# A change to a kernel

A Trainium2 kernel in raw Bass. Each change is traced through the code before it is run; then its result is given, and at the end why.

## The inputs

From the reference program:

~~~python
D_MODEL = 1024
BATCH = 1
SEQ = 1024
DEPTH = 1
GRID_W = 64
CTX_LEN = 256
RET_HEADS = 4
RET_DV = D_MODEL // (2 * RET_HEADS)
RET_DK = RET_DV // 2
HG_HEADS = 4
HG_DV = D_MODEL // (2 * HG_HEADS)
HG_DK = HG_DV
RET_QK_W = RET_HEADS * RET_DK
RET_V_W = RET_HEADS * RET_DV
HG_K_W = HG_HEADS * HG_DK
HG_V_W = HG_HEADS * HG_DV
PROJ_WIDTHS = (RET_QK_W, RET_QK_W, RET_V_W, RET_V_W, HG_K_W, HG_K_W, HG_K_W, HG_V_W, HG_V_W)
PROJ_W = sum(PROJ_WIDTHS)
CHUNK = 64
ROPE_BASE = 10000.0
EPS = 1e-6
N_EXPERTS = 32
TOP_K = 4
D_FF = D_MODEL
SWIGLU_LIMIT = 7.0
SWIGLU_ALPHA = 1.702
MOE_BLOCK = 128
kernel_name = "hybrid_retention_hgrn2_moe_dit"
_drawn_inputs = setup_inputs
def setup_inputs(seed: int = 0) -> dict:
    key = jax.random.key(seed)
    ks = jax.random.split(key, 20)
    f32 = jnp.float32
    sd = D_MODEL ** -0.5
    nrm = lambda k, s: jax.random.normal(k, s, f32)
    return {
        "x": nrm(ks[0], (BATCH, SEQ, D_MODEL)),
        "c": nrm(ks[1], (BATCH, D_MODEL)),
        "ctx": nrm(ks[2], (BATCH, CTX_LEN, D_MODEL)),
        "c_ctx": nrm(ks[3], (D_MODEL,)),
        "w_ada": nrm(ks[4], (DEPTH, D_MODEL, 6 * D_MODEL)) * sd,
        "b_ada": nrm(ks[5], (DEPTH, 6 * D_MODEL)) * 0.02,
        "norm_mix_w": 1.0 + 0.02 * nrm(ks[6], (DEPTH, D_MODEL)),
        "norm_ffn_w": 1.0 + 0.02 * nrm(ks[7], (DEPTH, D_MODEL)),
        "w_in": nrm(ks[8], (DEPTH, D_MODEL, PROJ_W)) * sd,
        "w_out": nrm(ks[9], (DEPTH, D_MODEL, D_MODEL)) * sd,
        "hg_lb": nrm(ks[10], (DEPTH + 1, 2, HG_K_W)) * 0.5,
        "hg_norm_w": 1.0 + 0.02 * nrm(ks[11], (DEPTH, HG_DV)),
        "router_w": nrm(ks[12], (DEPTH, D_MODEL, N_EXPERTS)) * sd,
        "router_b": nrm(ks[13], (DEPTH, N_EXPERTS)) * 0.01,
        "w1": nrm(ks[14], (DEPTH, N_EXPERTS, D_MODEL, 2 * D_FF)) * sd,
        "b1": nrm(ks[15], (DEPTH, N_EXPERTS, 2 * D_FF)) * 0.02,
        "w2": nrm(ks[16], (DEPTH, N_EXPERTS, D_FF, D_MODEL)) * (D_FF ** -0.5),
        "b2": nrm(ks[17], (DEPTH, N_EXPERTS, D_MODEL)) * 0.02,
        "norm_final_w": 1.0 + 0.02 * nrm(ks[18], (D_MODEL,)),
    }
def setup_inputs(seed=0):
    import zlib
    import numpy as np
    out = dict(_drawn_inputs(seed))
    spreads = {}
    factors = {'hg_lb': 2.714,
     'hg_norm_w': 2.982,
     'router_b': 2.855,
     'b1': 6.587,
     'b2': 8.0,
     'norm_final_w': 2.874}
    for name, (base, spread) in spreads.items():
        noise = np.random.default_rng([zlib.crc32(name.encode()), seed]).standard_normal(out[name].shape)
        drawn = base * np.exp(spread * noise) if base else spread * noise
        out[name] = jnp.asarray(drawn.astype(out[name].dtype))
    for name, factor in factors.items():
        out[name] = (out[name] * factor).astype(out[name].dtype)
    return out
~~~

## The kernel

This version passes the check below. Parts that the changes do not touch are left out, as marked.

~~~python
from contextlib import ExitStack
from itertools import accumulate
import numpy as np
import concourse.bass as bass
from concourse import mybir
F32 = mybir.dt.float32
F32R = mybir.dt.float32r
U32 = mybir.dt.uint32
I32 = mybir.dt.int32
ALU = mybir.AluOpType
ACT = mybir.ActivationFunctionType
AX = mybir.AxisListType
# ... lines 13 to 16 left out
CT, LT = CTX // P, SEQ // P
NT = CT + LT
N = CTX + SEQ
HEADS = 4
# ... lines 21 to 23 left out
NE = 32
# ... lines 25 to 28 left out
PARTS = SEQ // CAP
UNITS = NE + TOPK * SEQ // CAP
SLOTS = 4
WSLOT = 2048
PIECES, RING = 12, 4
# ... lines 34 to 83 left out
class Machine:
# ... lines 85 to 92 left out
    def ps(self, name, shape=(P, 512), dt=F32):
# ... lines 94 to 106 left out
def modulate(nc, m, dram, keep):
    with ExitStack() as ctx:
# ... lines 109 to 124 left out
        tp = [t.ps(f"tp{i}") for i in range(TURNS)]
        pa = t.ps("pa")
        pr = [t.ps(f"pr{i}") for i in range(4)]
# ... lines 128 to 292 left out
def hgrn2(nc, m, dram, keep):
    with ExitStack() as ctx:
        t = Machine(nc, ctx).stage(keep)
        HT = LT // 2
        HALF_TILE = LEVELS[0]
        HN = HT * P
        NL = len(LEVELS)
        DIFF = 8 * (NL - 1)
        NF, FB = len(FINE), 2 * FINE[0]
# ... lines 302 to 316 left out
        aheadB = [at("h_aheadB0", HT * STEP, B_at + 12 * HN, F32)]
        assert B_at + 12 * HN + 4 * HT * STEP <= keep["rqk_at"] + 4 * NT * HEADS * P
# ... lines 319 to 334 left out
        aheadB.append(t.sb("h_aheadB1", [P, HT * STEP]))
# ... lines 336 to 338 left out
        picked = t.sb("h_picked", [P, NF, FB])
# ... lines 340 to 345 left out
        power = t.sb("h_power", [P, HT])
# ... lines 347 to 364 left out
        pj = [t.ps(f"h_pj{i}") for i in range(2)]
        ps = [t.ps(f"h_ps{i}") for i in range(4)]
        po = t.ps("h_po")
        tb = [t.ps("h_tb"), po]
        ups = ps + tb
# ... lines 370 to 372 left out
        picked st_ready o_done squared mean_ready root_ready o_ready early_high early_low rows_done rows_taken""".split()
        S = {x: t.sem("h_" + x) for x in names}
# ... lines 375 to 418 left out
        def gate_bank(x):
            return ps[x % 4] if x < LT else pj[x % 2]
# ... lines 421 to 491 left out
        def _(pe):
            def values(x, which):
                tok = slice(x * P, (x + 1) * P)
                out = ps[x % 4]
# ... lines 496 to 525 left out
            def queries(h, j):
                turned_products(h, 6 + j, 2, CTX + j * 512, CTX + (j + 1) * 512).then_inc(S["q_done"], 1)
# ... lines 528 to 569 left out
                    c = 4 * g + i
                    tt = pe.transpose(tb[n % 2][:, i * P:(i + 1) * P], kdec[d][:, c * P:(c + 1) * P], ident[:])
                tt.then_inc(S["turned"], 1)
            def updates(h):
                pe.wait_ge(S["picked"], 2 * LT * h)
                pe.wait_ge(S["val_in"], 16 * (h + 1))
                if h == 0:
                    pe.wait_ge(S["g_copied"], LT)
                for n in range(6):
                    d, g = divmod(n, 3)
                    pe.wait_ge(S["ktok_ready"], 6 * h + n + 1)
                    for i in range(min(4, NT - 4 * g)):
                        c = 4 * g + i
                        mm = pe.matmul(ups[n][:, i * P:(i + 1) * P], ktok[d][:, c, :], val[:, c, :], start=True, stop=True)
                    mm.then_inc(S["u_done"], 1)
            def scores(h, j):
                half, i = divmod(j, HT)
                out = ps[j % 4]
                if j >= 4:
                    pe.wait_ge(S["picked"], 2 * (LT * h + j - 3))
                elif j == 0:
                    pe.wait_ge(S["states"], 2 * (LT + 1) * h + LT + 1)
                elif j == 3:
                    pe.wait_ge(S["states"], 2 * (LT + 1) * (h + 1))
                if i == 0:
                    pe.wait_ge(S["lev_ready"], 2 * h + half + 1)
                pe.matmul(out[:, 0:P], wk[:, NL, i * P:(i + 1) * P], q[:, j * P:(j + 1) * P], start=True, stop=True)
                for l, hl in enumerate(LEVELS[:2]):
                    for a in range(0, P, 2 * hl):
                        for key_at, query_at in ((a, a + hl), (a + hl, a)):
                            pe.matmul(out[key_at:key_at + hl, query_at:query_at + hl], wk[:, l, i * P + key_at:i * P + key_at + hl],
                                      wq[:, l, i * P + query_at:i * P + query_at + hl], start=True, stop=True)
                for r in range(NF):
                    for a in range(0, P, FB):
                        c = slice(i * P + a, i * P + a + FB)
                        mm = pe.matmul(out[a:a + FB, P + r * FB:P + (r + 1) * FB], wk[:, r + 2, c], wq[:, r + 2, c], start=True, stop=True)
                mm.then_inc(S["s_done"], 1)
            def output(h, j):
                n = LT * h + j
                if j == 0:
                    pe.wait_ge(S["dec_ready"], 6 * h + 6)
                    pe.wait_ge(S["states"], 2 * (LT + 1) * (h + 1))
                pe.wait_ge(S["picked"], 2 * n + 1)
                pe.wait_ge(S["st_ready"], n + 1)
                if j == HT:
                    pe.wait_ge(S["o_ready"], LT * h + HT)
                at = slice((j % HT) * P, (j % HT + 1) * P)
                pe.matmul(po[:, at], st[j % 2][:], val[:, CT + j, :], start=True, stop=False)
                for d in range(2):
                    pe.matmul(po[:, at], qdec[d][:, j * P:(j + 1) * P], state[d][:, j, :], start=False, stop=False)
                for a in range(0, P, FB):
                    b = slice(a, a + FB)
                    mm = pe.matmul(po[b, at], near[j % 2][b, :], val[b, CT + j, :], start=False, stop=True)
                mm.then_inc(S["o_done"], 1)
            def keep_warm(bank, n):
                for _ in range(n):
                    pe.matmul(bank[:, 0:P], ident[:], ident[:], start=True, stop=True)
            values(0, (0, 1))
            values(1, (0, 1))
            values(0, (2,))
            values(1, (2,))
            for x in range(2, NT):
                values(x, (0, 1, 2))
            for i in range(6):
                gates_of_keys(0, i)
            queries(0, 0)
            queries(0, 1)
            for x in range(6):
                output_gates(x)
            turn_keys(0, 0)
            turn_keys(0, 1)
            for n in range(2, 6):
                output_gates(4 + n)
                turn_keys(0, n)
            output_gates(10)
            output_gates(11)
            updates(0)
            for x in range(12, 2 * LT):
                output_gates(x)
            for h in range(HEADS):
# ... lines 650 to 688 stand in the diff
                        gates_of_keys(h + 2, 0)
                        gates_of_keys(h + 2, 1)
                    else:
                        pe.wait_ge(S["q_ready"], 2 * HEADS - 1)
                        keep_warm(pj[0], 30)
                        for x in range(EARLY_FIRST):
                            early_rows(x)
        @block.scalar
        def _(act):
            def high_rows(x):
                j = 0 if x < 2 else 1 if x < 6 else 2
                tok = slice(x * P, (x + 1) * P)
                act.wait_ge(keep["u_ready"], KT * (j + 1))
                act.activation(uhi[:, :, tok], uT[:, :, tok], ACT.Copy).then_inc(S["u_high"], 1)
            def high_values(half):
                act.wait_ge(keep["hv_w_in"][half], 16)
                act.activation(vhi[half][:], slots[2 + half][:], ACT.Copy).then_inc(S["vw_high"], 1)
            def high_chunk(n):
                act.wait_ge(w_in[n % 2], 16 * (n // 2 + 1))
                act.activation(Whi[n % 2], W[n % 2], ACT.Copy).then_inc(S["cw_high"], 1)
            def high_gates(pair):
                act.wait_ge(gw_in[pair], 16)
                act.activation(g_hi[pair][:], g_raw[pair][:], ACT.Copy).then_inc(S["gw_high"], 1)
            def high_early(half):
                act.wait_ge(keep["p_w_in"][half], 16)
                act.wait_ge(S["u_done"], 6 * HEADS)
                act.activation(early_hi[half][:], slots[half][:], ACT.Copy).then_inc(S["early_high"], 1)
            def value(x):
                act.wait_ge(S["v_done"], x + 1)
                if x >= 4:
                    act.wait_ge(v_out[x % 4], 16 * (x // 4))
                act.activation(vout[x % 4][:], ps[x % 4][:], ACT.Copy).then_inc(S["v_copied"], 1)
            def output_gate(x):
                act.wait_ge(S["g_done"], x + 1)
                if x >= 2:
                    act.wait_ge(g_out[x % 2], 16 * (x // 2))
                act.activation(gout[x % 2][:], gate_bank(x)[:, 0:PAIR], ACT.Copy).then_inc(S["g_copied"], 1)
            def copy_z(h, i):
                d, j = divmod(i, 3)
                a, z = RNG[j]
                act.wait_ge(S["z_done"], 6 * h + i + 1)
                if j < 2 and h:
                    act.wait_ge(S["lev_ready"], 2 * h - 1)
                elif h >= 2:
                    act.wait_ge(S["lev_ready"], 2 * h - 2)
                to = keyA[d][:, a:z] if j < 2 else keyB[h % 2][d][:]
                act.activation(to, pj[i % 2][:, 0:z - a], ACT.Copy).then_inc(S["z_copied"], 1)
            def logs(h):
                for d in range(2):
                    act.wait_ge(S["z_copied"], 6 * h + 3 * d + 3)
                    for x, _ in key_pieces(h, d):
                        act.activation(x, x, ACT.Sigmoid).then_inc(S["z_sig"], 1)
                if h:
                    act.wait_ge(S["lev_sub"], DIFF * (h - 1) + DIFF // 2)
                if h == 1:
                    gates_out(act, 2 * LT)
                for d in range(2):
                    act.wait_ge(S["z_sig"], 4 * h + 2 * d + 2)
                    for (x, _), (to, _), (ahead, _) in zip(key_pieces(h, d), cum_pieces(h), ahead_pieces(h)):
                        act.activation(ahead[:, :, 1:STEP] if d else to, tiles(x) if d else x, ACT.Ln, scale=bound[:, h, d, 1:2], bias=bound[:, h, d, 0:1]).then_inc(S["logf"], 1)
            def key_decays(h):
                act.wait_ge(S["cumulated"], 6 * h + 3)
                act.wait_ge(S["u_done"], 6 * h)
                for x, part in cum_pieces(h):
                    for i, to in enumerate(range(part.start, part.stop, P)):
                        k = act.activation(kdec[0][:, to:to + P], tiles(x)[:, i], ACT.Exp, scale=-1.0, bias=tiles(x)[:, i, P - 1:P])
                k.then_inc(S["exped"], 1)
                act.wait_ge(S["cumulated"], 6 * h + 6)
                act.wait_ge(S["gate_part"], h)
                for x, part in ahead_pieces(h):
                    act.activation(tiles(kdec[1][:, part]), x[:, :, 0:P], ACT.Exp).then_inc(S["exped"], 1)
            def query_decays(h):
                act.wait_ge(S["o_done"], LT * h)
                for half in range(2):
                    act.activation(qdec[0][:, half * HN:(half + 1) * HN], latent_cum(h, half), ACT.Exp).then_inc(S["exped"], 1)
                for half in range(2):
                    x = ahead_pieces(h)[half][0] if half else ahead_pieces(h)[half][0][:, CT:]
                    for i in range(HT):
                        k = act.activation(tiles(qdec[1])[:, half * HT + i], x[:, i, 0:P], ACT.Exp, scale=-1.0, bias=x[:, i, P:STEP])
                k.then_inc(S["exped"], 1)
# ... lines 769 to 801 left out
            def first_level(h, half):
                act.wait_ge(S["s_done"], LT * h + half * HT)
# ... lines 804 to 810 left out
                for i in range(HT):
                    mf, mb = fwd[:, i, 0, HALF_TILE - 1:HALF_TILE], bwd[:, i, 1, 0:1]
                    act.activation(k4[:, i, 0], fwd[:, i, 0], ACT.Exp, scale=-1.0, bias=mf)
                    k = act.activation(k4[:, i, 1], bwd[:, i, 1], ACT.Exp, bias=middle[:, h % 2, 1, half * HT + i:half * HT + i + 1])
                k.then_inc(S["lev_exp"], 1)
                for i in range(HT):
                    mf, mb = fwd[:, i, 0, HALF_TILE - 1:HALF_TILE], bwd[:, i, 1, 0:1]
                    act.activation(q4[:, i, 0], bwd[:, i, 0], ACT.Exp, scale=-1.0, bias=mb)
                    k = act.activation(q4[:, i, 1], fwd[:, i, 1], ACT.Exp, bias=middle[:, h % 2, 0, half * HT + i:half * HT + i + 1])
                k.then_inc(S["lev_exp"], 1)
            def levels(h, half, which):
                for l in which:
                    if l == 0:
                        first_level(h, half)
                        continue
                    act.wait_ge(S["lev_sub"], DIFF * h + half * DIFF // 2 + 4 * l)
                    for x in (wk, wq):
                        act.activation(x[:, l, :], x[:, l, :], ACT.Exp).then_inc(S["lev_exp"], 1)
            def roots(h, half):
                act.wait_ge(S["o_done"], LT * h + (half + 1) * HT)
                act.wait_ge(S["o_ready"], LT * h)
                for j in range(half * HT, half * HT + HT):
                    if h or j:
                        act.wait_ge(S["squared"], LT * h + j)
                    act.activation(sq[:], po[:, (j % HT) * P:(j % HT + 1) * P], ACT.Square, accum_out=ms[:, j:j + 1]).then_inc(S["squared"], 1)
            high_values(0)
            high_rows(0)
            high_values(1)
            high_rows(1)
            for x in range(NT):
                if x + 2 < NT:
                    high_rows(x + 2)
                if x == 3:
                    high_chunk(0)
                elif x == 4:
                    high_chunk(1)
                elif x == 5:
                    high_gates(0)
                value(x)
            for i in range(6):
                copy_z(0, i)
                if i == 4:
                    high_chunk(2)
            act.wait_ge(S["bounds"], 3)
            logs(0)
            query_sig(0, 0)
            query_sig(0, 1)
            output_gate(0)
            key_decays(0)
            output_gate(1)
            output_gate(2)
            query_decays(0)
            totals(0)
            output_gate(3)
            output_gate(4)
            high_gates(1)
            output_gate(5)
            turned_keys(0, 0)
            turned_keys(0, 1)
            for n in range(2, 6):
                output_gate(4 + n)
                turned_keys(0, n)
                levels(0, 0, (n - 2,))
            for x in range(10, 2 * LT):
                output_gate(x)
                if x < 12:
                    levels(0, 0, ((4,), (5, 6))[x - 10])
            high_chunk(3)
            gate_sig(0)
            for h in range(HEADS):
                more = h + 1 < HEADS
                if more:
                    high_chunk(3 * h + 4)
                    for i in range(2):
                        copy_z(h + 1, i)
                else:
                    for x in range(EARLY_FIRST):
                        early_rows(x)
                for l in range(NL):
                    levels(h, 1, (l,))
                    if l == 3:
                        roots(h, 0)
                    if more and l in (0, 1, 3, 5):
# ... lines 894 to 902 stand in the diff
                    early_rows(EARLY - 1)
                roots(h, 1)
                if more:
                    query_sig(h + 1, 1)
                    if h + 2 < HEADS:
                        high_chunk(3 * h + 6)
                    query_decays(h + 1)
                    totals(h + 1)
                    for n in range(6):
                        turned_keys(h + 1, n)
                        levels(h + 1, 0, ((), (0,), (), (1,), (), (2,))[n])
                    if h + 2 == HEADS:
                        high_early(0)
                        high_early(1)
                    levels(h + 1, 0, range(3, NL))
                    gate_sig(h + 1)
        @block.gpsimd
        def _(g):
            def levels(h, half, which):
                g.wait_ge(S["s_done"], LT * h + half * HT)
                if h == 0 and half == 0:
                    g.wait_ge(S["v_done"], NT)
                    values_out(g)
                for l in which:
                    hl = LEVELS[l]
                    nb = P // (2 * hl)
                    by_tile = lambda x: x.rearrange("p i (b f n) -> p i b f n", f=2, n=hl)
                    fwd, bwd = by_tile(tiles(latent_cum(h, half))), by_tile(latent_ahead(h, half))
                    k4, q4 = by_tile(tiles(wk[:, l, :])), by_tile(tiles(wq[:, l, :]))
                    mf = fwd[:, :, :, 0, hl - 1:hl].to_broadcast((P, HT, nb, hl))
                    mb = bwd[:, :, :, 1, 0:1].to_broadcast((P, HT, nb, hl))
                    for out, x, y in ((k4[:, :, :, 0], mf, fwd[:, :, :, 0]), (k4[:, :, :, 1], bwd[:, :, :, 1], mb),
                                      (q4[:, :, :, 0], mb, bwd[:, :, :, 0]), (q4[:, :, :, 1], fwd[:, :, :, 1], mf)):
                        g.tensor_tensor(out, x, y, ALU.subtract).then_inc(S["lev_sub"], 1)
            def gates(h):
                g.wait_ge(S["g_sig"], h + 1)
                g.tensor_tensor(gate_row, gate_tanh(h), gate_row, ALU.mult).then_inc(S["gate_part"], 1)
                g.wait_ge(S["gate_part"], h + 1)
                g.tensor_tensor(gate, gate, nw[:].unsqueeze(1).to_broadcast((P, LT, P)), ALU.mult).then_inc(S["gate_ready"], 1)
            def roots(h, half):
                x = ms[:, half * HT:(half + 1) * HT]
                g.wait_ge(S["squared"], LT * h + (half + 1) * HT)
                g.tensor_scalar(x, x, 1.0 / P, 4.0 * EPS, ALU.mult, ALU.add).then_inc(S["mean_ready"], 1)
                g.wait_ge(S["mean_ready"], 2 * h + half + 1)
                g.tensor_tensor(x, x, power[:], ALU.pow).then_inc(S["root_ready"], 1)
            t.clear_stale(g)
            g.wait_ge(S["const_in"], 64)
            g.wait_ge(S["power_set"], 1)
            for h in range(-1, HEADS):
                if h >= 0:
                    levels(h, 1, range(1, NL))
                    roots(h, 0)
                if h + 1 < HEADS:
                    g.wait_ge(S["cumulated"], 6 * h + 12)
                    levels(h + 1, 0, range(1, 3))
                    if h >= 0:
                        roots(h, 1)
                    levels(h + 1, 0, range(3, NL))
                    gates(h + 1)
                else:
                    roots(h, 1)
        @block.vector
        def _(v):
            c = Steps(v, S["dve"])
            def modulated(j):
                a, z = RNG[j]
                b = 1 if j == 0 else 0
                for k in range(KT):
                    v.tensor_scalar(uT[:, k, a:z], uT[:, k, a:z], keep["acol"][:, k, b:b + 1], keep["bcol"][:, k, b:b + 1], ALU.mult, ALU.add).then_inc(keep["u_ready"], 1)
            def low_rows(x):
                tok = slice(x * P, (x + 1) * P)
                v.wait_ge(S["u_high"], x + 1)
                v.tensor_tensor(ulo[:, :, tok], uT[:, :, tok], uhi[:, :, tok].bitcast(F32), ALU.subtract).then_inc(S["u_low"], 1)
            def low_values(half):
                v.wait_ge(S["vw_high"], half + 1)
                v.tensor_tensor(slots_r[2 + half][:], slots[2 + half][:], vhi[half][:].bitcast(F32), ALU.subtract).then_inc(S["vw_low"], 1)
            def low_chunk(n):
                v.wait_ge(S["cw_high"], n + 1)
                v.tensor_tensor(Wlo[n % 2], W[n % 2], Whi[n % 2].bitcast(F32), ALU.subtract).then_inc(S["cw_low"], 1)
            def low_gates(pair):
# ... lines 983 to 987 left out
            def cumulate(h, d):
# ... lines 989 to 996 left out
                for x in (a[:, 0:HT], a[:, HT:], b):
# ... lines 998 to 1006 left out
            def queries(h, j):
                v.wait_ge(S["q_sig"], 2 * h + j + 1)
                at = slice(j * 512, (j + 1) * 512)
                v.scalar_tensor_tensor(q[:, at], q[:, at], 1.0, pj[j][:], ALU.add, ALU.mult).then_inc(S["q_ready"], 1)
            def middles(h, d):
                v.wait_ge(S["cumulated"], 6 * h + 3 * d + 3)
                for half in range(2):
                    c = (latent_ahead(h, half) if d else tiles(latent_cum(h, half)))[:, :, HALF_TILE - 1 + d]
                    v.tensor_scalar(middle[:, h % 2, d, half * HT:(half + 1) * HT], c, -1.0, None, ALU.mult).then_inc(S["middles"], 1)
# ... lines 1016 to 1025 left out
            def level(h, half, l):
                lo, hl = half * HN, LEVELS[l]
                k0, k1 = (latent_key(h, d, half) for d in range(2))
                at = 4 * NL * h + half * 2 * NL
                if l == 0:
                    v.wait_ge(S["s_done"], LT * h + half * HT)
                    if h == 0 and half == 0:
                        v.wait_ge(S["v_done"], NT)
                    v.tensor_tensor(wk[:, NL, :], k0, k1, ALU.add).then_inc(S["lev_sum"], 1)
                k4 = view(wk[:, l, :], hl)
                v.wait_ge(S["lev_exp"], at + 2 * l + 1)
                v.tensor_tensor(k4[:, :, 0], k4[:, :, 0], view(k0, hl)[:, :, 0], ALU.mult).then_inc(S["lev_mul"], 1)
                v.tensor_tensor(k4[:, :, 1], k4[:, :, 1], view(k1, hl)[:, :, 1], ALU.mult).then_inc(S["lev_mul"], 1)
                v.wait_ge(S["lev_exp"], at + 2 * l + 2)
                v.tensor_tensor(wq[:, l, :], wq[:, l, :], q[:, lo:lo + HN], ALU.mult).then_inc(S["lev_ready" if l == NL - 1 else "lev_mul"], 1)
            def states(h, d):
                s = Steps(v, S["states"], 2 * (LT + 1) * h + (LT + 1) * d)
                v.wait_ge(S["totals"], 4 * h + 4)
                v.wait_ge(S["o_done"], LT * h)
                if h == 0:
                    v.wait_ge(S["g_done"], LT)
                v.wait_ge(S["u_done"], 6 * h + 3 * d + 3)
                U = lambda i: ups[3 * d + i // 4][:, (i % 4) * P:(i % 4 + 1) * P]
                x, a = state[d], total[:, d, :]
                s.link(v.tensor_copy(x[:, LT, :], U(d)))
                first, order = (0, range(LT - 1)) if d == 0 else (LT - 1, range(LT - 1, 0, -1))
                s.link(v.scalar_tensor_tensor(x[:, first, :], x[:, LT, :], a[:, 1 - d:2 - d], U(1 - d), ALU.mult, ALU.add))
                for j in order:
                    to = j + 1 if d == 0 else j - 1
                    s.link(v.scalar_tensor_tensor(x[:, to, :], x[:, j, :], a[:, CT + j:CT + j + 1], U(CT + j), ALU.mult, ALU.add))
                assert s.n == LT + 1
            def pick(h, j):
                n = LT * h + j
                v.wait_ge(S["s_done"], n + 1)
                if n:
                    v.wait_ge(S["st_ready"], n)
                if n >= 2:
                    v.wait_ge(S["o_done"], n - 1)
                v.tensor_tensor(st[j % 2][:], ps[j % 4][:, 0:P], far[:], ALU.mult).then_inc(S["picked"], 1)
                v.tensor_tensor(picked[:], ps[j % 4][:, P:P + NF * FB].rearrange("p (r n) -> p r n", r=NF), masks[:], ALU.mult).then_inc(S["picked"], 1)
                v.wait_ge(S["picked"], 2 * n + 2)
                v.tensor_reduce(near[j % 2][:], picked[:].rearrange("p r n -> p n r"), AX.X, ALU.add).then_inc(S["st_ready"], 1)
            def finish(h, half):
                v.wait_ge(S["root_ready"], 2 * h + half + 1)
                v.wait_ge(S["gate_ready"], h + 1)
                for j in range(half * HT, half * HT + HT):
                    v.scalar_tensor_tensor(gate[:, j, :], po[:, (j % HT) * P:(j % HT + 1) * P], ms[:, j:j + 1], gate[:, j, :], ALU.mult, ALU.mult).then_inc(S["o_ready"], 1)
            for x in (aheadA, aheadB[0]):
                set_ahead(x)
            modulated(0)
            low_rows(0)
            low_rows(1)
            low_values(0)
            low_values(1)
            modulated(1)
            for x in range(2, 6):
                low_rows(x)
            modulated(2)
            for x in range(6, NT):
                low_rows(x)
            v.memset(power[:], -0.5).then_inc(S["power_set"], 1)
            v.wait_ge(keep["lb_ready"], 2)
            for n, (src, sign) in enumerate([(keep["lb"], 1.0), (keep["oml"], 1.0), (keep["oml"], -1.0)]):
                v.tensor_scalar(bound[:, :, :, n], src[:].rearrange("p (d h) -> p h d", d=2), sign, None, ALU.mult).then_inc(S["bounds"], 1)
            low_chunk(0)
            low_chunk(1)
            low_gates(0)
            low_chunk(2)
            v.wait_ge(S["bounds"], 3)
            v.wait_ge(S["const_in"], 64)
            for h in range(-1, HEADS):
                now, more = h >= 0, h + 1 < HEADS
                if now:
                    if h == 0:
                        low_chunk(3)
                    pick(h, 0)
                    pick(h, 1)
                    if more:
                        low_chunk(3 * h + 4)
                    pick(h, 2)
                    pick(h, 3)
                    for l in range(NL):
# ... lines 1108 to 1113 stand in the diff
                if h == 0:
                    v.wait_ge(S["g_done"], 2 * LT)
                    set_ahead(aheadB[1])
                if now:
                    pick(h, HT + 1)
# ... lines 1119 to 1126 stand in the diff
                    keys(h + 1, 0)
                    if not now:
                        queries(0, 0)
                        queries(0, 1)
                    decayed_keys(h + 1, 0)
                    keys(h + 1, 1)
                    decayed_keys(h + 1, 1)
                    if now:
                        queries(h + 1, 0)
                        finish(h, 1)
                        queries(h + 1, 1)
                        if h + 2 < HEADS:
                            low_chunk(3 * h + 6)
                    else:
                        low_gates(1)
                    decayed_queries(h + 1, 0)
                    decayed_queries(h + 1, 1)
                    for l in range(NL):
                        level(h + 1, 0, l)
                        if l == 4 and h + 2 == HEADS:
                            low_early(0)
                            low_early(1)
                        if l == NL - 2:
                            states(h + 1, 0)
                    states(h + 1, 1)
                else:
                    finish(h, 1)
ROW_JOBS = [O_RQ, O_RV, O_RG]
def load_row_weights(sp, dram, keep, n, half):
    i = (2 * n + half) % SLOTS
    w = dram["w_in"][0].rearrange("(k p) n -> p k n", p=P)[:, half * (KT // 2):(half + 1) * (KT // 2), ROW_JOBS[n]:ROW_JOBS[n] + 512]
    sp.dma_start(keep["slots"][i][:].rearrange("p (k n) -> p k n", k=KT // 2), w).then_inc(keep["p_w_in"][i], 16)
def project_retention(nc, m, dram, keep):
    with ExitStack() as ctx:
        t = Machine(nc, ctx).stage(keep)
        KH = KT // 2
        uhi, ulo, slots, slots_r = keep["uhi"], keep["uT_r"], keep["slots"], keep["slots_r"]
        held = t.sb("p_held", [P, 2 * WSLOT])
        whi = keep["early_hi"] + [t.sb("p_whi2", [P, WSLOT], F32R)]
        turns_at = -(-nc.sbuf_base // 32) * 32
        whi.append(t.sb("p_whi3", [P, WSLOT], F32R))
        turns = [[nc.alloc_sbuf_tensor_at(f"p_turn{b}{n}", [P, 2 * HEADS * HALF], F32, offset=turns_at + 4 * 2 * HEADS * HALF * (4 * b + n)) for n in range(4)] for b in range(2)]
        adarow = t.sb("p_adarow", [KT, 512])
        cos = t.sb("p_cos", [P, LT, HALF])
        sin = t.sb("p_sin", [P, LT, HALF])
        row_of = t.sb("p_row_of", [P, KT, KT])
        pb = [t.ps(f"p_pb{i}") for i in range(4)]
        prow = t.ps("p_row")
        names = "w_high w_low done taken zeroed row_set ada_added row_summed row_ready row_out b_in trig_in g_sig turned_part turned".split()
        S = {x: t.sem("p_" + x) for x in names}
        w_in = keep["p_w_in"]
        JOBS = [(keep["rqk"], 0, NT - EARLY), (keep["rv"], 0, NT), (keep["rg"], CT, NT)]
        BASE = [0, NT - EARLY, 2 * NT - EARLY, 2 * NT - EARLY + LT]
        sc = keep["silu"]
        acc = keep["rg"][:].rearrange("p i n -> p (i n)")
        LANDS = 4
        land = [keep["rv"][:].rearrange("p i n -> p (i n)")[:, (i + 1) * D:(i + 2) * D] for i in range(LANDS)]
        ada_in = [t.sem(f"p_ada_in{i}") for i in range(LANDS)]
        CHUNKS = 4 * KT
        assert nc.sbuf_base <= keep["ret_top"]
        block = ctx.enter_context(nc.Block())
        @block.sync
        def _(sp):
            wa = dram["w_ada"][0].rearrange("(p k) n -> p k n", k=KT)
            def load_ada(n):
                k, c = divmod(n, 4)
                if n >= LANDS:
                    sp.wait_ge(S["ada_added"], n - LANDS + 1)
                sp.dma_start(land[n % LANDS], wa[:, k, (2 + c) * D:(3 + c) * D]).then_inc(ada_in[n % LANDS], 16)
            for n in range(LANDS):
                load_ada(n)
            sp.dma_start(adarow[:], dram["b_ada"][0, 2 * D:].rearrange("(r n) -> r n", n=512)).then_inc(S["b_in"], 16)
            for half in range(2):
                if half:
                    sp.wait_ge(keep["merged_out"], 16 * HEADS)
                load_row_weights(sp, dram, keep, 1, half)
            sp.dma_start(cos[:].rearrange("p a b -> p (a b)"), dram["cos"]).then_inc(S["trig_in"], 16)
            sp.dma_start(sin[:].rearrange("p a b -> p (a b)"), dram["sin"]).then_inc(S["trig_in"], 16)
            sp.dma_start(keep["dcol"][:], dram["retcols"]).then_inc(keep["decay_in"], 16)
            sp.dma_start(keep["decay"][:], dram["retdecay"]).then_inc(keep["decay_in"], 16)
# ... lines 1207 to 1218 left out
        def _(pe):
            def keep_warm(n):
                for _ in range(n):
                    pe.matmul(prow[:, 0:P], keep["ident"][:], keep["ident"][:], start=True, stop=True)
            keep_warm(18)
            for n, (_, first, end) in enumerate(JOBS):
                for i in range(first, end):
# ... lines 1226 to 1235 left out
                    for k in range(KT):
                        s = (2 * n + k // KH) % SLOTS
                        if n and i == first and k % KH == 0:
                            if n == 1:
                                keep_warm(6)
# ... lines 1241 to 1322 left out
def retention(nc, m, dram, keep):
    with ExitStack() as ctx:
# ... lines 1325 to 1337 left out
        tb = [t.ps(f"r_tb{i}") for i in range(2)]
        pu = [t.ps(f"r_pu{i}") for i in range(3)]
        ps = t.ps("r_ps")
        po = [t.ps(f"r_po{i}") for i in range(2)]
        names = """eps_set dve kd_ready qd_ready qk_turned qd_turned qT_ready kT_ready qdT_ready
        u_done states_ready s_done st_ready o_done squared root_ready inverted o_ready""".split()
        S = {x: t.sem("r_" + x) for x in names}
# ... lines 1345 to 1355 left out
        def _(pe):
# ... lines 1357 to 1378 left out
            def scores(h, g):
# ... lines 1380 to 1383 left out
                for i in range(4):
                    mm = pe.matmul(ps[:, i * P:(i + 1) * P], kT[h % 2][:, 4 * g + i, :], qT[h % 2][:, 4 * g + i, :], start=True, stop=True)
# ... lines 1386 to 1397 left out
            def keep_warm(bank, n):
                for _ in range(n):
                    pe.matmul(bank[:, 0:P], ident[:], ident[:], start=True, stop=True)
            keep_warm(pu[0], 6)
            turn_qk(0)
            keep_warm(pu[0], 10)
# ... lines 1404 to 1406 left out
            for h in range(HEADS):
                more = h + 1 < HEADS
                if h == 0:
                    keep_warm(po[0], 6)
                if more:
# ... lines 1412 to 1416 left out
                if more:
# ... lines 1418 to 1484 left out
        def _(v):
# ... lines 1486 to 1504 left out
            def masked(h, g):
# ... lines 1506 to 1508 left out
                v.tensor_tensor(st[h % 2][:, 4 * g:4 * g + 4, :], ps[:].rearrange("p (i n) -> p i n", i=4), decay[:, h].unsqueeze(1).to_broadcast((P, 4, P)), ALU.mult).then_inc(S["st_ready"], 1)
# ... lines 1510 to 1527 left out
def route(nc, m, dram, keep):
    with ExitStack() as ctx:
# ... lines 1530 to 1567 left out
        more = t.sb("o_more", [NE, 3, PARTS])
# ... lines 1569 to 1571 left out
        tb = [t.ps(f"o_tb{i}") for i in range(2)]
        py = [t.ps(f"o_py{j}", [P, 2, 512]) for j in range(2)]
        pl, pp = t.ps("o_pl"), t.ps("o_pp")
# ... lines 1575 to 1578 left out
        S = {n: t.sem("o_" + n) for n in names}
# ... lines 1580 to 1627 left out
        def _(pe):
# ... lines 1629 to 1687 left out
            def keep_warm(n, bank=LT % 2):
                for _ in range(n):
                    pe.matmul(py[bank][:, 0, 0:P], ident[:], ident[:], start=True, stop=True)
            keep_warm(12, 1)
            turn_merged(0)
            for i in range(LT):
                if i + 1 < LT:
                    if i == 0:
                        keep_warm(14, 1)
# ... lines 1697 to 1708 left out
            keep_warm(7)
            places(LT - 2)
            keep_warm(8)
# ... lines 1712 to 1775 left out
        def _(v):
# ... lines 1777 to 1881 left out
            c.link(v.tensor_tensor(more[:, 1, :], cnt[:, 0:1].to_broadcast((NE, PARTS)), begin, ALU.subtract))
            c.link(v.tensor_scalar(more[:, 0, :], more[:, 1, :], 0.0, None, ALU.is_gt))
            c.link(v.memset(more[0:1, 0, 0:1], 1.0))
            v.tensor_reduce(n_parts[:], more[:, 0, :], AX.X, ALU.add).then_inc(S["unit_step"], 1)
# ... lines 1886 to 1888 left out
            c.link(v.tensor_tensor(more[:, 2, :], cnt[:, 1:2].to_broadcast((NE, PARTS)), iota[:, 0:PARTS], ALU.add))
            for j in range(PARTS):
                c.did(v.tensor_scalar(mine[:, j, :], iota[:, 0:UNITS], more[:, 2, j:j + 1], more[:, 0, j:j + 1], ALU.is_equal, ALU.mult))
# ... lines 1892 to 1895 left out
            c.did(v.tensor_scalar(units[:, 1, :], mine[:, 0, :], more[:, 1, 0:1], None, ALU.mult))
            c.link(v.tensor_scalar(units[:, 3, :], mine[:, 0, :], begin_all[:, 0:1], None, ALU.mult))
            for j in range(1, PARTS):
                c.did(v.scalar_tensor_tensor(units[:, 1, :], mine[:, j, :], more[:, 1, j:j + 1], units[:, 1, :], ALU.mult, ALU.add))
# ... lines 1900 to 1955 left out
def experts(nc, m, dram, keep):
    with ExitStack() as ctx:
# ... lines 1958 to 1960 left out
        more = [t.sb_twice(f"e_slot{i}", [P, WSLOT]) for i in range(SLOTS, PIECES)]
        raw = keep["slots"] + [x[0] for x in more]
        wlo = keep["slots_r"] + [x[1] for x in more]
# ... lines 1964 to 1978 left out
        acc = [t.ps(f"e_acc{i}", [P, NB, 512]) for i in range(3)]
        tb = [t.ps(f"e_tb{i}") for i in range(2)]
# ... lines 1981 to 1983 left out
        S = {n: t.sem("e_" + n) for n in names}
# ... lines 1985 to 2079 left out
        def _(pe):
# ... lines 2081 to 2085 left out
            def keep_warm(n):
                for _ in range(n):
                    pe.matmul(acc[0][:, 0, 0:P], ident[:], ident[:], start=True, stop=True)
            keep_warm(24)
# ... lines 2090 to 2092 left out
            keep_warm(8)
# ... lines 2094 to 2471 left out
~~~

## The check

Each version is built for the chip and then run in the instruction-level simulator with its race detector on. The run must end, and the outputs must be finite and agree with the reference within bounds. A version can fail by a data race, a semaphore race, a deadlock, NaN or inf, wrong values, a read of memory that it has not written, or a refusal by the build. The simulator fills memory that was never written with NaN and refuses most reads of bytes that still belong to an earlier tile. The race detector takes semaphore waits and drains, with what follows from them, as order. Queue order serves between TensorE's matmuls and transposes, except in the row-tile case below; on another engine it does not order a compute instruction's write after an earlier compute instruction's read, whatever the distance. It also counts as data races, when nothing orders them, two engines on one PSUM bank and 32-partition quadrant, reads included; two matmuls from different row tiles of one tiling mode into one bank and quadrant; and two Pool instructions in which different Q7 cores both read or both write the same 16 partitions, the cores being counted from each operand's start partition. A wait on an engine's compute instruction covers its earlier compute instructions. Most reads of SBUF or PSUM bytes last written under another tensor's name are refused, padding included.

## Change 1, to the kernel above

~~~diff
--- before.py
+++ after.py
@@ -650,39 +650,34 @@
                 more = h + 1 < HEADS
                 for j in range(HT):
                     scores(h, j)
-                    if j:
-                        if j == 1:
-                            keep_warm(ps[2], 4 if h else 20)
-                        output(h, j - 1)
+                    if j >= 2:
+                        output(h, j - 2)
                 if more:
                     gates_of_keys(h + 1, 2 if h else 0)
                 else:
                     early_rows(EARLY_FIRST)
-                output(h, HT - 1)
+                for j in range(HT - 2, HT):
+                    output(h, j)
                 if more:
                     for i in range(3 if h else 1, 6):
                         gates_of_keys(h + 1, i)
+                    queries(h + 1, 0)
                 else:
                     for x in range(EARLY_FIRST + 1, EARLY):
                         early_rows(x)
-                pe.wait_ge(S["picked"], 2 * (LT * h + 1))
-                keep_warm(ps[0], 8)
                 for j in range(HT, LT):
                     scores(h, j)
-                    if j > HT:
-                        if j == HT + 1:
-                            pe.wait_ge(S["picked"], 2 * (LT * h + 3))
-                            keep_warm(ps[2], 7)
-                        output(h, j - 1)
-                if more:
-                    queries(h + 1, 0)
-                output(h, LT - 1)
+                    if j >= HT + 2:
+                        output(h, j - 2)
                 if more:
                     queries(h + 1, 1)
+                for j in range(LT - 2, LT):
+                    output(h, j)
+                if more:
                     for n in range(6):
-                        if n in (2, 4):
+                        if n in (0, 2, 4):
                             pe.wait_ge(S["picked"], 2 * (LT * h + 7))
-                            keep_warm(ps[2], 10)
+                            keep_warm(ps[2], 8)
                         turn_keys(h + 1, n)
                     updates(h + 1)
                     if h + 2 < HEADS:
@@ -894,9 +889,10 @@
                         copy_z(h + 1, (2, 3, None, 4, None, 5)[l])
                     elif not more and l in (1, 3, 5):
                         early_rows(EARLY_FIRST + l // 2)
+                    if more and l == 4:
+                        high_chunk(3 * h + 5)
                 if more:
                     logs(h + 1)
-                    high_chunk(3 * h + 5)
                     key_decays(h + 1)
                     query_sig(h + 1, 0)
                 elif EARLY > EARLY_FIRST + 3:
@@ -1108,6 +1104,8 @@
                         level(h, 1, l)
                         if l == 4:
                             finish(h, 0)
+                        if l == 5 and more:
+                            low_chunk(3 * h + 5)
                     pick(h, HT)
                 if more:
                     cumulate(h + 1, 0)
@@ -1119,8 +1117,6 @@
                     pick(h, HT + 2)
                 if more:
                     cumulate(h + 1, 1)
-                    if now:
-                        low_chunk(3 * h + 5)
                 if now:
                     pick(h, HT + 3)
                 if more:
~~~

### Trace

1. The diff, hunk by hunk.
 - PE, first half of a head: output lags scores by two instead of one. A `keep_warm(ps[2], …)` is dropped, and outputs HT-2 and HT-1 follow the first `gates_of_keys`/`early_rows`. Touches ps, po, st, near, `s_done`, `o_done`.
 - PE, second half: `queries(h+1, 0)` moves ahead of `scores(h, HT)`, and `queries(h+1, 1)` moves ahead of the last two outputs. Two waits on `picked`, with their warm-ups on ps[0] and ps[2], are removed. Touches pj[0], pj[1], q, `q_done`.
 - PE: a warm-up on ps[2] is added before `turn_keys(h+1, 0)`, each with 8 matmuls.
 - ACT: `high_chunk(3h+5)` moves from after `logs(h+1)` to after level l == 4. Touches W, Whi, `cw_high`.
 - DVE: `low_chunk(3h+5)` moves from after `cumulate(h+1, 1)` to l == 5. Touches Wlo, `cw_low`.

2. Constants: CTX=256 and SEQ=1024 give LT=8, HT=4, NT=10. PE order for head h is now s0 s1 s2 o0 s3 o1, gates, o2 o3, remaining gates, queries 0, s4 s5 s6 o4 s7 o5, queries 1, o6 o7, then turns and updates.

3. Do the two st/near buffers stand a lag of two? `pick` has `if n >= 2: v.wait_ge(S["o_done"], n - 1)`. For h=0, pick 2 waits for o_done 1 (o0), issued after s2. Pick 3 waits for 2 (o1), issued after s3. Pick 6 waits for 5 (o4), after s6, and pick 7 waits for 6 (o5), after s7. Each output waits only for its own pick (`picked` 2n+1, `st_ready` n+1). Pick 2 needs s2 and o0; o0 needs pick 0. No circle, and st[j%2] is rewritten only after o(j-2) completes.

4. Do scores overwrite a ps bank still being read? ps[j % 4] is reused at j≥4, with `pe.wait_ge(S["picked"], 2 * (LT * h + j - 3))`. For s4 that is 2(8h+1), exactly the wait removed before the ps[0] warm-up; for s6 it is 2(8h+3), the other removed one. For j<3, `states` first direction releases ups[0..2]=ps[0..2]; j==3 waits for both directions. The banks keep their guards inside `scores`.

5. po: `output` j==0 waits for all of `states`, so the updates in ups[5]=po have been consumed. o4 waits `o_ready` 8h+4, set by `finish(h, 0)` after ACT's squares. ACT `roots(h, 0)` starts only after o_done 8h+4, when o0..o3 have all ended, so no ACT read meets a PE write. o2 and o3 now stand back to back: o2 ends with partial-row matmuls and o3 opens with a full one. These are different tiling modes, and the partial matmuls of both outputs pair the same rows `b` with the same output partitions. Different row tiles of one mode do not share a quadrant. Closed.

6. Does the early `queries(h+1, 0)` lose an order the old place supplied? Formerly q_done 2(h+1)+1 came after all eight scores on PE; now it comes after only s0..s3. The sigmoid code is left out, but `queries` on DVE updates `q[:, at]` with `at = slice(j * 512, (j + 1) * 512)` after `q_sig`, and reads pj[j]. For j=0 that covers columns 0..511, read by scores j=0..3 (`q[:, j * P:(j + 1) * P]`), which precede the queries on PE. The Trainium skill's TensorE page has MATMULs start and complete in program order, so q_done covers them. DVE's reads of this half in `level(h, 0, …)` ended before s0 through `lev_ready`. Scores 4..7 read columns 512..1023, replaced only after q_done for j=1, and queries 1 still follows s7. The halves match the new placement.

7. pj[0] and pj[1] for the queries: gates 4 and 5 leave z there for `copy_z`. The waits inside `turned_products` are left out. In the prologue, `queries(0, 0)` and `queries(0, 1)` stand straight after the six `gates_of_keys(0, i)`, the same adjacency, so nothing in the printed lines shows that the move removes a release. The next user of pj[0] is still `gates_of_keys(h + 2, 0)`, after updates.

8. Can ACT overwrite Whi while PE reads it? Chunk 3h+5 takes slot (3h+5)%2, that of chunk 3h+3, used by gates i=0..2. By l == 4 ACT has run copy_z i=0..4, and copy_z i=2 waited `z_done` 6(h+1)+3. All three users are complete. The low part: DVE waits `cw_high` 3h+6, which follows those waits on ACT, so Wlo's slot is free as well. The raw W is covered by `w_in[n % 2]`. Numbering stays monotonic: low 3h+4 comes after pick 1, low 3h+5 at l == 5, low 3h+6 later.

9. Does the early chunk wait create a circle? PE queries 0 needs cw_low 3h+6, from DVE at l == 5. DVE first passes `finish(h, 0)` at l == 4, needing ACT roots and thus o3; PE has issued o3 before the queries. ACT levels 0..4 need s_done 8h+4 and `lev_sub`, and GpSimd does its levels before its `roots(h, 0)`. If queries need copy_z 5 at ACT l == 5, that needs only gate 5, already issued, and `lev_sub`. PE then reaches s4, which waits `lev_ready` 2h+2 after DVE's last level. No edge runs back to s4. The SP load of chunk 3h+5 lies in omitted lines; in the old order its consumer already preceded pick 7, and no printed wait ties it to s4 or later.

10. Second-half progress: pick 4 needs s5's predecessor s4 and o2; cumulate(h+1, 0) needs ACT `logs`, which needs z copies and lev_sub. Pick 5 and pick 6 need s5, s6, o4; o4 needs `finish(h, 0)`, past. Pick 7 needs o5, which needs pick 5. queries 1 before o6 needs only chunk data and pj[1], so ACT's `roots(h, 1)` still receives o7. ACT `query_sig(h+1, 0)` is met earlier than before.

11. Last head: ACT takes the first early rows before levels; PE's `early_rows(EARLY_FIRST)` precedes o2 and o3. ACT reads that row at l=1, ahead of `roots` at l=3, which needs o3; the next row is at l=3 after roots, and PE issues it after o3. Orders agree.

12. The new warm-up at n=0 waits `picked` 2(8h+7), so pick 6, ps[2]'s last reader, has finished. Its matmuls are overwritten by `updates` with start=True; nothing reads between. It follows o7, so the wait has been met already.

13. Riskiest access: the earlier rewrite of q's first half, closed by the 512-column slice together with PE completion order. Second: the earlier overwrite of Whi, closed by copy_z's wait for z_done. The residual doubt is the unprinted SP loads and turned_products waits. The forecast is that it ends with correct values.

Verdict before the run: it passes the check (chance of passing: 85 in 100).

### Result

The version passed the check. It also gave the right result on a Trainium2 chip.

## Why change 1 passed

A near version deadlocked:

~~~text
DeadlockException: Deadlock detected!
simulate(): machine quiescent with 40 timeline(s) still parked — deadlock:
  core 0 I-1866: parked on SemWait { wait: SyncWait { sync_type: semaphore, id: 183, ant_name: Some("h_cw_low"), wait_mode: sem_ge_imm, wait_value: Some(6), wait_reg: None }, receive_overhead_ns: 29 }
  core 0 I-1883: parked on DeviceA
~~~

From that version to this one:

~~~diff
--- before.py
+++ after.py
@@ -890,7 +890,8 @@
                     elif not more and l in (1, 3, 5):
                         early_rows(EARLY_FIRST + l // 2)
+                    if more and l == 4:
+                        high_chunk(3 * h + 5)
                 if more:
                     logs(h + 1)
-                    high_chunk(3 * h + 5)
                     key_decays(h + 1)
                     query_sig(h + 1, 0)
@@ -1104,4 +1105,6 @@
                         if l == 4:
                             finish(h, 0)
+                        if l == 5 and more:
+                            low_chunk(3 * h + 5)
                     pick(h, HT)
                 if more:
@@ -1115,6 +1118,4 @@
                 if more:
                     cumulate(h + 1, 1)
-                    if now:
-                        low_chunk(3 * h + 5)
                 if now:
                     pick(h, HT + 3)
~~~

The riskiest move is `queries(h + 1, 0)` to before `scores(h, HT)` on TensorE. For h=0 its chunk is 5, so it needs `cw_low` 6.

DVE must therefore produce that chunk without any score from the second half. It does: `if l == 5 and more: low_chunk(3 * h + 5)` stands before `pick(h, HT)`. Of TensorE the preceding DVE work needs `s_done` 4, for `finish(h, 0)` o3, and through ACT's `copy_z` the products of gates 0 to 4; TensorE issues all of that before the queries. ACT supplies `cw_high` 6 through `if more and l == 4: high_chunk(3 * h + 5)`, also before s4 is needed.

The near version kept `low_chunk(3 * h + 5)` behind `pick(h, HT)` and `cumulate(h + 1, 1)`. At h=0 that pick waits for `s_done` 5, which s4 gives, while s4 stands behind the queries parked on `cw_low` at 6. The order follows from the printed code; the queries' own wait on `cw_low` lies in the left-out `turned_products`, and the message's semaphore and value fit it; that I-1866 is a TensorE instruction of `queries(1, 0)` is likely, since the message does not name it.

The early rewrite of q is safe too: `slice(j * 512, (j + 1) * 512)` with j=0 covers only columns of s0 to s3, which complete before the queries on TensorE.

The trace in hindsight. The forecast was right. Step 9 decided it: no edge from chunk 5 back to s4, since what DVE's work up to l == 5 needs of TensorE (`s_done` 8h+4, o3 and, through ACT, gates 0 to 4) is issued before the queries.

Step 3 is false in "Each output waits only for its own pick": `output` also waits for `dec_ready` and `states` at j=0, and for `o_ready` 8h+4 at j=4. Step 7 is false in "The next user of pj[0] is still `gates_of_keys(h + 2, 0)`": at h=2 the code takes `keep_warm(pj[0], 30)`. Step 9 is too narrow in "that needs only gate 5, already issued, and `lev_sub`": before `copy_z` 5 ACT also passes `roots(h, 0)`, which needs o3, and `high_chunk(3 * h + 5)`, which needs its load, and from h=1 that copy waits for `lev_ready` 2h; none of the printed waits among these leads back to s4.

Steps 7, 8 and 9 rested on the left-out `turned_products` and SP loads. The near message shows a wait for `cw_low` 6, without naming the engine; the passing run settles the open doubt about those loads in the simulator, and the separate chip result gave right values.

To carry over. When a consumer moves ahead of other work on one engine's queue, check that its producer on another engine does not stand behind a wait that the overtaken work must satisfy, as `low_chunk` did behind `pick(h, HT)`.
